# Rework of where the last projection weights' high halves sit in `UP_EVEN`, with a new load, consume and refetch order for the first expert's up rows

A Trainium2 kernel in raw Bass, reviewed for correctness before it was run.

## The reference

~~~python
import math
import jax, jax.numpy as jnp
from jax import lax
import numpy as np
D_MODEL = 1024
BATCH = 1
SEQ = 256
DEPTH = 1
CONV_CH = 512
CONV_WIDTH = 31
N_HEADS = 8
HEAD_DIM = 64
ATTN_W = N_HEADS * HEAD_DIM
MOBA_BLOCK = 256
MOBA_TOPK = 3
Q_CHUNK = 128
N_EXPERTS = 32
TOP_K = 4
D_FF = D_MODEL
SWIGLU_LIMIT = 7.0
SWIGLU_ALPHA = 1.702
MOE_ROWS = 256
N_IN = 2 * CONV_CH + 3 * ATTN_W + 2 * D_MODEL
EPS = 1e-6
kernel_name = "hybrid_conformer_moba_moe_block"
def rms_norm(x, g):
    xf = x.astype(jnp.float32)
    y = xf * lax.rsqrt(jnp.mean(xf * xf, axis=-1, keepdims=True) + EPS)
    return (y * g.astype(jnp.float32)).astype(x.dtype)
def layer_norm(x, g, b):
    xf = x.astype(jnp.float32)
    mu = jnp.mean(xf, axis=-1, keepdims=True)
    var = jnp.mean(jnp.square(xf - mu), axis=-1, keepdims=True)
    y = (xf - mu) * lax.rsqrt(var + EPS)
    return (y * g.astype(jnp.float32) + b.astype(jnp.float32)).astype(x.dtype)
def alibi_slopes():
    return 2.0 ** (-8.0 * jnp.arange(1, N_HEADS + 1, dtype=jnp.float32) / N_HEADS)
def conformer_conv(u, dw, dw_b, ln_g, ln_b, w_o):
    a, g = jnp.split(u, 2, axis=-1)
    h = a * jax.nn.sigmoid(g)
    h = lax.conv_general_dilated(
        h, dw[:, None, :].astype(h.dtype), window_strides=(1,),
        padding=[(CONV_WIDTH - 1, 0)],
        dimension_numbers=("NWC", "WIO", "NWC"),
        feature_group_count=CONV_CH) + dw_b
    h = jax.nn.silu(layer_norm(h, ln_g, ln_b))
    return h @ w_o
def moba_attention(q, k, v, q_g, k_g):
    B, S = q.shape[0], q.shape[1]
    q = rms_norm(q, q_g).transpose(0, 2, 1, 3)
    k = rms_norm(k, k_g).transpose(0, 2, 1, 3)
    v = v.transpose(0, 2, 1, 3)
    nb = -(-S // MOBA_BLOCK)
    pad = nb * MOBA_BLOCK - S
    k = jnp.pad(k, ((0, 0), (0, 0), (0, pad), (0, 0)))
    v = jnp.pad(v, ((0, 0), (0, 0), (0, pad), (0, 0)))
    kb = k.reshape(B, N_HEADS, nb, MOBA_BLOCK, HEAD_DIM)
    vb = v.reshape(B, N_HEADS, nb, MOBA_BLOCK, HEAD_DIM)
    kmean = jnp.mean(kb, axis=3)
    topk = min(MOBA_TOPK, nb)
    slopes = alibi_slopes()
    scale = HEAD_DIM ** -0.5
    bi = jnp.arange(B)[:, None, None, None]
    hi = jnp.arange(N_HEADS)[None, :, None, None]
    blk_ids = jnp.arange(nb)
    kpos = jnp.arange(MOBA_BLOCK)
    def chunk(c):
        t0 = c * Q_CHUNK
        qc = lax.dynamic_slice_in_dim(q, t0, Q_CHUNK, axis=2)
        t = t0 + jnp.arange(Q_CHUNK)
        own = t0 // MOBA_BLOCK
        gate = jnp.einsum("bhqd,bhnd->bhqn", qc, kmean).astype(jnp.float32)
        gate = jnp.where(blk_ids < own, gate, -jnp.inf)
        _, sel = lax.top_k(gate, topk)
        sel_ok = sel < own
        ks = kb[bi, hi, sel]
        vs = vb[bi, hi, sel]
        s_past = jnp.einsum("bhqd,bhqrkd->bhqrk", qc, ks).astype(jnp.float32) * scale
        dist_past = (t[None, None, :, None, None] - (sel[..., None] * MOBA_BLOCK + kpos)).astype(jnp.float32)
        s_past = s_past - slopes[None, :, None, None, None] * dist_past
        s_past = jnp.where(sel_ok[..., None], s_past, -jnp.inf)
        ko = lax.dynamic_index_in_dim(kb, own, axis=2, keepdims=False)
        vo = lax.dynamic_index_in_dim(vb, own, axis=2, keepdims=False)
        s_own = jnp.einsum("bhqd,bhkd->bhqk", qc, ko).astype(jnp.float32) * scale
        dist_own = t[:, None] - (own * MOBA_BLOCK + kpos)[None, :]
        s_own = jnp.where(dist_own[None, None] >= 0,
                          s_own - slopes[None, :, None, None] * dist_own.astype(jnp.float32)[None, None],
                          -jnp.inf)
        s = jnp.concatenate([s_past.reshape(B, N_HEADS, Q_CHUNK, topk * MOBA_BLOCK), s_own], axis=-1)
        p = jax.nn.softmax(s, axis=-1).astype(v.dtype)
        p_past = p[..., :topk * MOBA_BLOCK].reshape(B, N_HEADS, Q_CHUNK, topk, MOBA_BLOCK)
        p_own = p[..., topk * MOBA_BLOCK:]
        return (jnp.einsum("bhqrk,bhqrkd->bhqd", p_past, vs)
                + jnp.einsum("bhqk,bhkd->bhqd", p_own, vo))
    out = lax.map(chunk, jnp.arange(S // Q_CHUNK))
    return out.transpose(1, 0, 3, 2, 4).reshape(B, S, ATTN_W)
def moe_ffn(xf, w_router, b_router, w_ug, b_ug, w_down, b_down):
    T = xf.shape[0]
    logits = (xf @ w_router + b_router).astype(jnp.float32)
    top_v, top_i = lax.top_k(logits, TOP_K)
    gates = jax.nn.softmax(top_v, axis=-1)
    n_assign = T * TOP_K
    flat_e = top_i.reshape(-1)
    flat_t = jnp.arange(n_assign, dtype=jnp.int32) // TOP_K
    flat_g = gates.reshape(-1)
    order = jnp.argsort(flat_e)
    se = flat_e[order]
    counts = jnp.bincount(flat_e, length=N_EXPERTS)
    starts = jnp.cumsum(counts) - counts
    padded = (counts + MOE_ROWS - 1) // MOE_ROWS * MOE_ROWS
    pad_end = jnp.cumsum(padded)
    pad_start = pad_end - padded
    dest = pad_start[se] + jnp.arange(n_assign) - starts[se]
    n_blocks = -(-n_assign // MOE_ROWS) + N_EXPERTS
    n_rows = n_blocks * MOE_ROWS
    row_tok = jnp.zeros((n_rows,), jnp.int32).at[dest].set(flat_t[order])
    row_gate = jnp.zeros((n_rows,), jnp.float32).at[dest].set(flat_g[order])
    blk_e = jnp.minimum(jnp.searchsorted(pad_end, jnp.arange(n_blocks) * MOE_ROWS, side="right"),
                        N_EXPERTS - 1)
    def run(args):
        tok, g, e = args
        h = xf[tok] @ w_ug[e] + b_ug[e]
        a = jnp.minimum(h[:, :D_FF], SWIGLU_LIMIT)
        lin = jnp.clip(h[:, D_FF:], -SWIGLU_LIMIT, SWIGLU_LIMIT)
        act = a * jax.nn.sigmoid(SWIGLU_ALPHA * a) * (lin + 1.0)
        y = act @ w_down[e] + b_down[e]
        return y * g[:, None].astype(y.dtype)
    ys = lax.map(run, (row_tok.reshape(n_blocks, MOE_ROWS),
                       row_gate.reshape(n_blocks, MOE_ROWS), blk_e))
    return jnp.zeros_like(xf).at[row_tok].add(ys.reshape(n_rows, -1))
def setup_inputs(seed: int = 0) -> dict:
    key = jax.random.key(seed)
    ks = jax.random.split(key, 20)
    L, D, C, A, E, F = DEPTH, D_MODEL, CONV_CH, ATTN_W, N_EXPERTS, D_FF
    n = jax.random.normal
    f32 = jnp.float32
    return {
        "x": n(ks[0], (BATCH, SEQ, D), f32),
        "norm1_g": 1.0 + 0.01 * n(ks[1], (L, D), f32),
        "w_in": n(ks[2], (L, D, N_IN), f32) * D ** -0.5,
        "b_gates": 0.01 * n(ks[3], (L, 2 * D), f32),
        "conv_dw": n(ks[4], (L, CONV_WIDTH, C), f32) * CONV_WIDTH ** -0.5,
        "conv_dw_b": 0.01 * n(ks[5], (L, C), f32),
        "conv_ln_g": 1.0 + 0.01 * n(ks[6], (L, C), f32),
        "conv_ln_b": 0.01 * n(ks[7], (L, C), f32),
        "w_conv_out": n(ks[8], (L, C, D), f32) * C ** -0.5,
        "q_norm_g": 1.0 + 0.01 * n(ks[9], (L, HEAD_DIM), f32),
        "k_norm_g": 1.0 + 0.01 * n(ks[10], (L, HEAD_DIM), f32),
        "w_attn_out": n(ks[11], (L, A, D), f32) * A ** -0.5,
        "w_out": n(ks[12], (L, D, D), f32) * D ** -0.5,
        "norm2_g": 1.0 + 0.01 * n(ks[13], (L, D), f32),
        "w_router": n(ks[14], (L, D, E), f32) * D ** -0.5,
        "b_router": 0.01 * n(ks[15], (L, E), f32),
        "w_up_gate": n(ks[16], (L, E, D, 2 * F), f32) * D ** -0.5,
        "b_up_gate": 0.01 * n(ks[17], (L, E, 2 * F), f32),
        "w_down": n(ks[18], (L, E, F, D), f32) * F ** -0.5,
        "b_down": 0.01 * n(ks[19], (L, E, D), f32),
    }
def reference(x, norm1_g, w_in, b_gates, conv_dw, conv_dw_b, conv_ln_g, conv_ln_b, w_conv_out,
              q_norm_g, k_norm_g, w_attn_out, w_out, norm2_g, w_router, b_router,
              w_up_gate, b_up_gate, w_down, b_down):
    B, S, D = x.shape
    h = x
    c1 = 2 * CONV_CH
    c2 = c1 + ATTN_W
    c3 = c2 + ATTN_W
    c4 = c3 + ATTN_W
    for l in range(DEPTH):
        u = rms_norm(h, norm1_g[l])
        proj = u @ w_in[l]
        y_conv = conformer_conv(proj[..., :c1], conv_dw[l], conv_dw_b[l],
                                conv_ln_g[l], conv_ln_b[l], w_conv_out[l])
        q = proj[..., c1:c2].reshape(B, S, N_HEADS, HEAD_DIM)
        k = proj[..., c2:c3].reshape(B, S, N_HEADS, HEAD_DIM)
        v = proj[..., c3:c4].reshape(B, S, N_HEADS, HEAD_DIM)
        y_attn = moba_attention(q, k, v, q_norm_g[l], k_norm_g[l]) @ w_attn_out[l]
        g = jax.nn.sigmoid(proj[..., c4:] + b_gates[l])
        mixed = g[..., :D] * y_conv + g[..., D:] * y_attn
        h = h + mixed @ w_out[l]
        u2 = rms_norm(h, norm2_g[l]).reshape(B * S, D)
        h = h + moe_ffn(u2, w_router[l], b_router[l], w_up_gate[l], b_up_gate[l],
                        w_down[l], b_down[l]).reshape(B, S, D)
    return h
_drawn_inputs = setup_inputs
def setup_inputs(seed=0):
    import zlib
    import numpy as np
    out = dict(_drawn_inputs(seed))
    spreads = {}
    factors = {'norm1_g': 2.987,
     'b_gates': 8.0,
     'conv_dw_b': 8.72,
     'conv_ln_g': 68.217,
     'conv_ln_b': 76.35,
     'q_norm_g': 22.674,
     'k_norm_g': 8.0,
     'b_router': 10.332,
     'b_up_gate': 25.768,
     'b_down': 95.153,
     'norm2_g': 12.052}
    for name, (base, spread) in spreads.items():
        noise = np.random.default_rng([zlib.crc32(name.encode()), seed]).standard_normal(out[name].shape)
        drawn = base * np.exp(spread * noise) if base else spread * noise
        out[name] = __import__('jax').numpy.asarray(drawn.astype(out[name].dtype))
    for name, factor in factors.items():
        out[name] = (out[name] * factor).astype(out[name].dtype)
    return out
~~~

## The kernel before

This version passed the check below.

Parts that the change does not touch are left out, as marked.

~~~python
import concourse.bass as bass
from concourse import mybir
from contextlib import ExitStack
F32 = mybir.dt.float32
F32R = mybir.dt.float32r
I32 = mybir.dt.int32
U32 = mybir.dt.uint32
ALU = mybir.AluOpType
ACT = mybir.ActivationFunctionType
AX = mybir.AxisListType
P = 128
T = 256
MT = T // P
D = 1024
KD = D // P
CC = 512
KC = CC // P
TAPS = 31
WARM = 13
HEADS = 8
HD = 64
E = 32
TOPK = 4
FF = 1024
LIMIT = 7.0
ALPHA = 1.702
EPS = 1e-6
SLOTS = 32
REP = P // SLOTS
WIDE = 64
MAX_TILES = T // SLOTS
ITEMS = TOPK * T // SLOTS + E
T_FIRST, T_EXPERT, T_TILE, T_ORDER = 0, E + 1, E + 1 + ITEMS, E + 1 + 2 * ITEMS
T_LEAD = T_ORDER + E
TABLE = T_LEAD + 1
WIDE_FIRST, WIDE_EVERY = 7, 4
GROUPS = 9
UPS = 2
DOWNS = 1
DOWNK = KD // DOWNS
UPK = KD // UPS
FAR = 1e30
LARGEST = 3e38
def hybrid_block(nc, x, norm1_g, w_in, b_gates, conv_dw, conv_dw_b, conv_ln_g, conv_ln_b, w_conv_out,
                 q_norm_g, k_norm_g, w_attn_out, w_out, norm2_g, w_router, b_router,
                 w_up_gate, b_up_gate, w_down, b_down, out):
    ctx = ExitStack()
    with ctx:
        def sb(name, shape, dt=F32):
            return ctx.enter_context(nc.sbuf_tensor(name, shape, dt))
        def sem(name):
            return ctx.enter_context(nc.semaphore(name))
        def sb_placed(name, columns):
            t = sb(name, [P, columns])
            return t, nc.sbuf_base - 4 * columns
        UP_EVEN, EVEN_AT = sb_placed("up_even", KD * 2 * FF)
        UP_ODD, ODD_AT = sb_placed("up_odd", KD * 2 * FF)
        DOWN_EVEN, DOWN_AT = sb_placed("down_even", KD * D)
        DOWN_ODD, ODD_DOWN_AT = sb_placed("down_odd", KD * D)
        up = [r[:, :].rearrange("p (k n) -> p k n", k=KD) for r in (UP_EVEN, UP_ODD)]
        down = [r[:, :].rearrange("p (k n) -> p k n", k=KD) for r in (DOWN_EVEN, DOWN_ODD)]
        REG_U, REG_E = DOWN_ODD[:, 0:2048], DOWN_ODD[:, 4096:8192]
        E_AT = ODD_DOWN_AT + 4 * 4096
        REG_H = sb("reg_h", [P, 2048])
        REG_M = sb("reg_m", [P, 1280])
        REG_R = sb("reg_r", [P, 1152])
        slots = [REG_E, DOWN_EVEN[:, 0:4096], DOWN_EVEN[:, 4096:8192]]
        def part(name, at, column, n):
            return nc.alloc_sbuf_tensor_at(name, [P, n], F32R, offset=at + 4 * column)
        w_lo = [part("w_lo0", E_AT, 0, 4096), part("w_lo1", DOWN_AT, 0, 4096), part("w_lo2", DOWN_AT, 4096, 4096)]
        w_hi = [part("w_hi0", EVEN_AT, 0, 4096), part("w_hi1", EVEN_AT, 4096, 4096)]
        u_r = [[part(f"{n}{j}", EVEN_AT, 8192 + 2048 * j + 1024 * i, 1024)[:, :].rearrange("p (k t) -> p k t", k=KD // 2)
                for j in range(2)] for i, n in enumerate(("u_hi", "u_lo"))]
        cv_r = [u_r[i][1] for i in range(2)]
        m_r = [[part(f"{n}{j}", at, column + 512 * i, 512)[:, :].rearrange("p (k t) -> p k t", k=2)
# ... lines 76 to 113 left out
        ACT_A, ACT_B, ACT_C = [REG_M[:, 256 * i:256 * i + 256] for i in range(3)]
        actT = REG_R[:, 896:1152].rearrange("p (r s) -> p r s", r=KD)
        XT = REG_R[:, 0:KD * SLOTS].rearrange("p (k s) -> p k s", k=KD)
# ... lines 117 to 171 left out
        bank = [ctx.enter_context(nc.psum_tensor(f"bank{i}", [P, 512], F32)) for i in range(8)]
        UP, ROWS, GA, YB = bank[0:4]
        GT = ROWS[2 * E:4 * E, T:2 * T]
        def up_columns(a, k, q):
            return up[a][:, k, :].rearrange("p (g f) -> p g f", g=2)[:, :, 256 * q:256 * q + 256]
        S_BANKS, T_BANK, O_BANK = bank[4:6], bank[6], bank[7]
        PAR_BANK, RSTD_BANK = bank[4:6]
        PARTS = bank[6:8]
        COUNTS = ROWS[0:E, 2 * E:2 * E + 1]
        MEAN_BANK, VAR_BANK = bank[4:6]
        acc = bank[4:8]
        def sems(names):
            return [sem(n) for n in names.split()]
        g0_rest = sem("g0_rest")
        par_in, g1_in, small_in, bup_in, bdown_in, out_sem = sems("par_in g1_in small_in bup_in bdown_in out_sem")
        x_in = [sem(f"x_in{m}") for m in range(MT)]
        half_in = [[sem(f"half_in{s}_{b}") for b in range(2)] for s in range(2)]
        first_half_used = sem("first_half_used")
        g0_in = [sem(f"g0_in{c}") for c in range(4)]
        up_in = [[sem(f"up_in{a}_{c}") for c in range(UPS)] for a in range(2)]
        up_row = [sem(f"up_row{k}") for k in range(2)]
        first_row = [sem(f"first_row{k}") for k in range(7)]
        last_up = [sem(f"last_up{c}") for c in range(UPK)]
        last_in = [sem(f"last_in{c}") for c in range(5)]
        down_in = [[sem(f"down_in{a}_{c}") for c in range(DOWNS)] for a in range(2)]
        pool_const, expert_const = sems("pool_const expert_const")
        act_step, dve_step, pool_step = sems("act_step dve_step pool_step")
        bank_full = [sem(f"bank_full{i}") for i in range(4)]
        bank_free = [sem(f"bank_free{i}") for i in range(4)]
        ssx, rstd_ready, rstd_row, u_ready, par_full, par_ready = sems("ssx rstd_ready rstd_row u_ready par_full par_ready")
        w_hi_ready, w_lo_ready, u_hi_ready, u_lo_ready = sems("w_hi_ready w_lo_ready u_hi_ready u_lo_ready")
        mix_hi, mix_lo, cv_hi, cv_lo, o_hi = sems("mix_hi mix_lo cv_hi cv_lo o_hi")
        q_copied, qk_std, rqk_ready, qk_scaled, qkT_full, qkT_ready = sems("q_copied qk_std rqk_ready qk_scaled qkT_full qkT_ready")
        s_full, nmx_ready, exp_done, rsm_ready = sems("s_full nmx_ready exp_done rsm_ready")
        p_scaled, t_full, t_read, pv_done, o_read = sems("p_scaled t_full t_read pv_done o_read")
        a_ready, cv_done, csum_ready, norm_ready, cT_ready = sems("a_ready cv_done csum_ready norm_ready cT_ready")
# ... lines 208 to 214 left out
        xt_ready, scattered_left, scattered, hotT_full, hotT_ready = sems("xt_ready scattered_left scattered hotT_full hotT_ready")
        up_done = [sem(f"up_done{c}") for c in range(UPS)]
        down_left = sem("down_left")
        down_done = [sem(f"down_done{c}") for c in range(DOWNS)]
        clip_ready, lin_ready, sigm_ready, act_ready, actT_ready = sems("clip_ready lin_ready sigm_ready act_ready actT_ready")
        y_high, y_ready, moe_step = sems("y_high y_ready moe_step")
        out_first, out_second = sems("out_first out_second")
        block = ctx.enter_context(nc.Block())
        win = w_in.rearrange("(p k) n -> p k n", k=KD)
        ATT_W, CONV_W, OUT_W = GROUPS, GROUPS + 1, GROUPS + 2
        watt = w_attn_out.rearrange("(k p) n -> p k n", p=P)
        wconv = w_conv_out.rearrange("(k p) n -> p k n", p=P)
        wout = w_out.rearrange("(k p) n -> p k n", p=P)
        def half_source(i, b):
            ks, ns = slice(4 * b, 4 * b + 4), slice(512 * b, 512 * b + 512)
            if i < GROUPS:
                return win[:, ks, 512 * i:512 * i + 512]
            if i < OUT_W:
                return (watt, wconv)[i - ATT_W][:, :, ns]
            k = 4 * (i - OUT_W) + 2 * b
            return wout[:, k:k + 2, :]
        def place(i):
            return 1 + (i - 1) % 2 if i else 0
        def high(i):
            return w_hi[1 if i > OUT_W else i % 2]
        def w_whole(i):
            return [t.rearrange("p (k n) -> p k n", k=KD) for t in (high(i)[:, :], w_lo[place(i)][:, :], slots[place(i)])]
        def w_half(i, b):
            return [t[:, 2048 * b:2048 * b + 2048].rearrange("p (k n) -> p k n", k=4 if i < OUT_W else 2)
                    for t in (high(i), w_lo[place(i)], slots[place(i)])]
        def w_split(i, b):
            if i == 0:
                return [t[:, :, 256 * b:256 * b + 256] for t in w_whole(i)]
            return w_half(i, b)
        def arrived(eng, i, b):
            eng.wait_ge(half_in[(i - 1) % 2][b], 16 * ((i + 1) // 2))
        U_XT = 0
        U_G = U_XT + 4
        def group_use(i, b):
            return U_G + 2 * i + b
        U_ATT = U_G + 2 * GROUPS
        U_CONV = U_ATT + 4
        U_OUT = U_CONV + 4
        U_U2T = U_OUT + 4
        U_LOG = U_U2T + 4
        U_TAB = U_LOG + 1
        U_WIDE = U_TAB + 2
        U_KEYS = U_TAB + 3
        U_TURN = U_TAB + 6
        U_ENDS = U_TAB + 7
        U_ITEMS = U_TAB + 10
        SCORES = 2
        EXPS = SCORES + 1
        LAST_USE = [group_use(i, 1) for i in range(GROUPS)] + [U_ATT + 3, U_CONV + 3]
        def full(eng, u):
            eng.wait_ge(bank_full[u % 4], u // 4 + 1)
        def freed(eng, u):
            eng.wait_ge(bank_free[u % 4], u // 4 + 1)
        def used(eng, i):
            full(eng, LAST_USE[i])
        def half_used(eng, i, b):
            if b == 1 or i < 2:
# ... lines 277 to 287 left out
        def _(sp):
# ... lines 289 to 294 left out
            def load_up(a, c, e):
                n = 4 * FF
                sp.dma_start(up_part(a, c, n), w_up_gate[e, :, :].rearrange("(p k) n -> p (k n)", k=KD)[:, n * c:n * c + n]
                             ).then_inc(up_in[a][c // 2], 16)
            def load_up_rows(a, first, end, e):
                n = 2 * FF
                sp.dma_start((UP_EVEN, UP_ODD)[a][:, n * first:n * end],
                             w_up_gate[e, :, :].rearrange("(p k) n -> p (k n)", k=KD)[:, n * first:n * end]
                             ).then_inc(up_in[a][first // UPK], 16)
            def load_down(a, first, end, e):
                n = 2 * D
                sp.dma_start((DOWN_EVEN, DOWN_ODD)[a][:, n * first:n * end],
                             w_down[e, :, :].rearrange("(p r) n -> p (r n)", r=KD)[:, n * first:n * end]
                             ).then_inc(down_in[a][0], 16)
            def load_down_columns(a, first, end, e):
                sp.dma_start((DOWN_EVEN, DOWN_ODD)[a][:, first:end],
                             w_down[e, :, :].rearrange("(p r) n -> p (r n)", r=KD)[:, first:end]
                             ).then_inc(down_in[a][0], 16)
            def load_first_row(k, first=0, end=2 * FF):
                n = 2 * FF
                sp.dma_start(UP_EVEN[:, n * k + first:n * k + end],
                             w_up_gate[0, :, :].rearrange("(p k) n -> p (k n)", k=KD)[:, n * k + first:n * k + end]
                             ).then_inc(first_row[k], 16)
            def load_half(i, b):
                if i >= 3:
                    half_used(sp, i - 2, b)
                sp.dma_start(w_half(i, b)[2], half_source(i, b)).then_inc(half_in[(i - 1) % 2][b], 16)
            def load_parameters():
# ... lines 323 to 331 left out
                sp.dma_start(wr[:], w_router.rearrange("(p k) n -> p k n", k=KD)).then_inc(small_in, 16)
            first = w_whole(0)[2]
            for c in range(4):
                sp.dma_start(first[:, 2 * c:2 * c + 2, 0:256], win[:, 2 * c:2 * c + 2, 0:256]).then_inc(g0_in[c], 16)
            sp.dma_start(first[:, :, 256:512], win[:, :, 256:512]).then_inc(g0_rest, 16)
            for i in (1, 2):
                for b in range(2):
                    load_half(i, b)
            load_parameters()
            used(sp, 0)
            load_down(1, 1, 4, 1)
            sp.dma_start(up_part(0, 3, 4 * FF), w_up_gate[0, :, :].rearrange("(p k) n -> p (k n)", k=KD)[:, 12 * FF:16 * FF]
                         ).then_inc(first_row[6], 16)
            for i in range(3, CONV_W):
                for b in range(2):
                    load_half(i, b)
                if i in (3, 4):
                    load_up_rows(1, 3 + i, 4 + i, 1)
                if i == 5:
                    for q in range(4):
                        sp.dma_start(bup[q * E:(q + 1) * E, :].rearrange("e (g f) -> e g f", g=2),
                                     b_up_gate.rearrange("e (g h f) -> e g h f", g=2, h=4)[:, :, q, :]).then_inc(bup_in, 16)
            load_half(CONV_W, 0)
            load_first_row(4)
            load_half(CONV_W, 1)
            sp.wait_ge(pv_done, HEADS)
            sp.wait_ge(cv_done, 1)
            load_up(1, 2, 1)
            for b in range(2):
                load_half(OUT_W, b)
            load_up_rows(1, 2, 3, 1)
            sp.wait_ge(cv_lo, 2)
            load_up_rows(1, 3, 4, 1)
            for b in range(2):
                load_half(OUT_W + 1, b)
                load_first_row(b)
            sp.wait_ge(mix_ready, 4)
            load_up_rows(1, 0, 1, 1)
            sp.wait_ge(mix_lo, 4)
            load_down(1, 0, 1, 1)
            out_used(sp, 0)
            load_down(0, 0, 1, 0)
            out_used(sp, 1)
            load_up_rows(1, 1, 2, 1)
            load_down(0, 1, 2, 0)
            out_used(sp, 2)
            load_first_row(2)
            load_down(0, 2, 3, 0)
            load_first_row(5, 0, FF)
            sp.wait_ge(out_eighth, 1)
            load_first_row(3, 0, FF)
            load_down_columns(0, 6 * D, 7 * D, 0)
            out_used(sp, 3)
            load_first_row(3, FF, 2 * FF)
            load_first_row(5, FF, 2 * FF)
            load_down_columns(0, 7 * D, 8 * D, 0)
            def expert_of(t):
                return sp.value_load(cum[0:1, bass.ds(t + T_ORDER, 1)], min_val=0, max_val=E - 1)
            def items_before(t):
                return sp.value_load(cum[0:1, bass.ds(t + T_FIRST, 1)], min_val=1, max_val=ITEMS - 1)
            def fetch_up(a, e, items):
                n = UPK * 2 * FF
                for c in range(UPS):
                    sp.wait_ge(up_done[c], items)
                    sp.dma_start(up_part(a, c, n), w_up_gate[bass.ds(e, 1), :, :].rearrange("e (p k) n -> p (e k n)", k=KD)[:, n * c:n * c + n]
                                 ).then_inc(up_in[a][c], 16)
            def fetch_third_up(a, items):
                n = 2 * FF
                for first, end, c, done in ((0, 1, 0, up_row[0]), (1, 2, 0, up_row[1]), (2, 4, 0, up_done[0]),
                                            (4, 6, 1, up_done[1]), (6, 8, 1, up_done[1])):
                    sp.wait_ge(done, items)
                    sp.dma_start((UP_EVEN, UP_ODD)[a][:, n * first:n * end],
                                 w_up_gate[2, :, :].rearrange("(p k) n -> p (k n)", k=KD)[:, n * first:n * end]
                                 ).then_inc(up_in[a][c], 16)
            def fetch_down(a, e, items):
                n = DOWNK * D
                for c in range(DOWNS):
                    sp.wait_ge(down_done[c], items)
                    sp.dma_start(down_part(a, c, n), w_down[bass.ds(e, 1), :, :].rearrange("e (p r) n -> p (e r n)", r=KD)[:, n * c:n * c + n]
                                 ).then_inc(down_in[a][c], 16)
            def fetch_last_up(a, e, items):
                n = 2 * FF
                src = w_up_gate[bass.ds(e, 1), :, :].rearrange("e (p k) n -> p (e k n)", k=KD)
                sp.wait_ge(up_done[0], items)
                sp.dma_start(up_part(a, 0, UPK * n), src[:, 0:UPK * n]).then_inc(up_in[a][0], 16)
                sp.wait_ge(up_done[1], items)
                for c in range(UPK):
                    sp.dma_start(up_part(a, UPK + c, n), src[:, n * (UPK + c):n * (UPK + c + 1)]).then_inc(last_up[c], 16)
            def fetch_last_down(a, e, items):
                n = 2 * D
                sp.wait_ge(down_done[DOWNS - 1], items)
                src = w_down[bass.ds(e, 1), :, :].rearrange("e (p r) n -> p (e r n)", r=KD)
                for c in range(3):
                    sp.dma_start(down_part(a, c, n), src[:, n * c:n * c + n]).then_inc(last_in[c], 16)
                for half in range(2):
                    pair = [t.rearrange("p (r n) -> p r n", r=2)[:, :, 512 * half:512 * half + 512]
                            for t in (down_part(a, 3, n), src[:, 3 * n:4 * n])]
                    sp.dma_start(pair[0], pair[1]).then_inc(last_in[3 + half], 16)
            def fetch(t, a, down, up=fetch_up):
                items = items_before(t - 1)
                e = expert_of(t)
                up(a, e, items)
                down(a, e, items)
            sp.wait_ge(lead_ready, 1)
            lead = sp.value_load(cum[0:1, T_LEAD:T_LEAD + 1], min_val=1, max_val=ITEMS - 1)
# ... lines 437 to 492 left out
        def _(act):
# ... lines 494 to 504 left out
            nc.scalar.activation(st[:, 2:4], st[:, 0:2], ACT.Sqrt, bias=epst[:], scale=1.0 / D).then_inc(ssx, 1)
            def weights_high(i, b):
                if i == 0:
                    act.wait_ge(g0_rest, 16)
# ... lines 509 to 559 left out
            for i in range(16):
# ... lines 561 to 588 left out
                c, odd = divmod(i - EXPS - 4, 2)
                if 0 <= c < KC and not odd:
                    act.wait_ge(pv_done, 2 * c + 2)
                    nc.scalar.activation(ao_r[0][:, c, :], O_BANK[:, 0:T], ACT.Identity).then_inc(o_hi, 1)
                if i % 4 >= 2 and i < 12:
                    gate_bank(2 * (i // 4) + i % 2, ACT.Identity)
                if i in (3, 5, 7, 9):
                    b = (3, 5, 7, 9).index(i)
                    weights_high(7 + b // 2, b % 2)
                if i == 12:
                    for b in range(2):
                        weights_high(ATT_W, b)
            for b in range(6):
                freed(act, group_use(5, b))
            nc.scalar.activation(gates[:, 0:12, :], gates[:, 0:12, :], ACT.Sigmoid).then_inc(gates_ready, 1)
            gate_bank(6, ACT.Sigmoid)
            gate_bank(7, ACT.Sigmoid)
            weights_high(CONV_W, 0)
            act.wait_ge(var_full, 1)
            nc.scalar.activation(st[:, 8:10], VAR_BANK[:, 0:MT], ACT.Sqrt, bias=epst[:], scale=1.0 / CC).then_inc(conv_std, 1)
            for c in range(KC):
                if c % 2 == 0:
                    act.wait_ge(norm_ready, c // 2 + 1)
                nc.scalar.activation(cv[:, c, :], xc[:, c, :], ACT.Silu, bias=lnb[:, c:c + 1], scale=lng[:, c:c + 1]).then_inc(cT_ready, 1)
            for b in range(2):
                act.wait_ge(cT_ready, 2 * b + 2)
                nc.scalar.activation(cv_r[0][:, 2 * b:2 * b + 2, :], cv[:, 2 * b:2 * b + 2, :], ACT.Identity).then_inc(cv_hi, 1)
            weights_high(CONV_W, 1)
            full(act, U_ATT + 3)
            for b in range(2):
                weights_high(OUT_W, b)
            for b in range(4):
                act.wait_ge(mix_ready, b + 1)
                if b == 2:
                    full(act, U_CONV + 3)
                nc.scalar.activation(m_r[0][b], mixT[:, 2 * b:2 * b + 2, :], ACT.Identity).then_inc(mix_hi, 1)
            for b in range(2):
                out_used(act, b)
                weights_high(OUT_W + 1, b)
            step(nc.scalar.activation(st[:, 14:15], epst[:], ACT.Sqrt))
            def turned_half(m):
                u = U_U2T + 2 * m + 1
                full(act, u)
                nc.scalar.activation(u2T[:, 4:8, :], bank[u % 4][:].rearrange("p (a b) -> p a b", a=4),
                                     ACT.Identity).then_inc(bank_free[u % 4], 1)
            for m in range(MT):
                freed(act, U_OUT + m)
                step(nc.scalar.activation(junk2[:, 512:1024], hx[:, m, 0:512], ACT.Square, accum_out=st[:, 22 + m:23 + m]))
                step(nc.scalar.activation(st[:, 20 + m:21 + m], st[:, 22 + m:23 + m], ACT.Identity, bias=epst[:], scale=1.0 / D))
                freed(act, U_OUT + 2 + m)
                step(nc.scalar.activation(junk2[:, 512:1024], hx[:, m, 512:1024], ACT.Square, accum_out=st[:, 12 + m:13 + m]))
# ... lines 640 to 654 left out
            for half in range(2):
                act.dma_start(bdown[half * E:(half + 1) * E, :], b_down[:, 512 * half:512 * half + 512]).then_inc(bdown_in, 16)
            items = act.value_load(cum[0:1, E:E + 1], min_val=1, max_val=ITEMS - 1)
            with act.Fori(0, items) as n:
                act.wait_ge(clip_ready, n + 1)
# ... lines 660 to 662 left out
                for half, done in enumerate((down_left, down_done[DOWNS - 1])):
                    act.wait_ge(done, n + 1)
                    r = slice(half * 64, half * 64 + 64)
                    nc.scalar.activation(ys[0:64, half, :], YB[r, :], ACT.Identity, scale=gslot[r, :]).then_inc(y_high, 1)
            for half, done in enumerate((scattered_left, scattered)):
                act.wait_ge(done, items + 1)
                nc.scalar.activation(outs[:, 0, 512 * half:512 * half + 512], acc[half][:], ACT.Identity).then_inc(out_first, 1)
                act.wait_ge(out_first, half + 1)
                act.dma_start(out[0:P, 512 * half:512 * half + 512], outs[:, 0, 512 * half:512 * half + 512]).then_inc(out_sem, 16)
        @block.vector
        def _(dve):
            steps = [0]
            def done(ins):
                steps[0] += 1
                ins.then_inc(dve_step, 1)
                return steps[0]
            def step(ins):
                dve.wait_ge(dve_step, done(ins))
            nc.vector.memset(hotT[:].bitcast(F32), 0.0).then_inc(hotT_ready, 1)
            dve.wait_ge(g1_in, 16)
# ... lines 683 to 722 left out
            landed = [0] * KC
            def taps(first, end, channels=range(KC)):
                for w in range(first, end):
                    for c in channels:
# ... lines 727 to 825 left out
            def att_mix(b):
                u = U_ATT + b
                full(dve, u)
                nc.vector.tensor_tensor(mixT[:, 2 * b:2 * b + 2, :], bank[u % 4][:].rearrange("p (a b) -> p a b", a=2),
                                        gates[:, 8 + 2 * b:10 + 2 * b, :], ALU.mult).then_inc(bank_free[u % 4], 1)
# ... lines 831 to 836 left out
            for b in range(1, 4):
                att_mix(b)
            weights_low(CONV_W, 1)
            weights_low(OUT_W, 0)
            def mix_add(b):
                u = U_CONV + b
                full(dve, u)
                if b >= 1:
                    dve.wait_ge(mix_ready, b)
                nc.vector.tensor_tensor(prod, bank[u % 4][:].rearrange("p (a b) -> p a b", a=2),
                                        gates[:, 2 * b:2 * b + 2, :], ALU.mult).then_inc(bank_free[u % 4], 1)
                freed(dve, u)
                freed(dve, U_ATT + b)
                nc.vector.tensor_tensor(mixT[:, 2 * b:2 * b + 2, :], mixT[:, 2 * b:2 * b + 2, :], prod, ALU.add).then_inc(mix_ready, 1)
            def mix_low(b):
                dve.wait_ge(mix_hi, b + 1)
                nc.vector.tensor_tensor(m_r[1][b], mixT[:, 2 * b:2 * b + 2, :], m_r[0][b].bitcast(F32),
                                        ALU.subtract).then_inc(mix_lo, 1)
            mix_add(0)
            mix_add(1)
            mix_low(0)
            mix_add(2)
            mix_low(1)
            weights_low(OUT_W, 1)
            mix_add(3)
            mix_low(2)
            mix_low(3)
            for b in range(2):
                weights_low(OUT_W + 1, b)
            def add_to_h(n, m):
                u = U_OUT + 2 * n + m
                full(dve, u)
                hs = hx[:, m, n * 512:(n + 1) * 512]
                nc.vector.tensor_tensor(hs, hs, bank[u % 4][:], ALU.add).then_inc(bank_free[u % 4], 1)
            def build_hot(slot, e):
                for m in range(MT):
                    nc.vector.tensor_scalar(hot[:, m, :], slot, pos[:, m, e], st[:, 6 + m:7 + m], ALU.is_equal, ALU.mult).then_inc(hot_built, 1)
            def build_rest(slot, e):
                for m in range(MT):
                    nc.vector.tensor_scalar(hotg[:, m, :].rearrange("p (r s) -> p r s", r=REP),
# ... lines 877 to 879 left out
            def build_sel(e):
                nc.vector.tensor_scalar(sel[:], quarter_of[:], pick[:, e], None, ALU.mult).then_inc(sel_ready, 1)
            done(nc.vector.memset(lg[:, :, E:E + 4], -LARGEST))
            done(nc.vector.memset(top[:, :, 1, 0:4], -LARGEST))
            dve.wait_ge(pool_const, 14)
            build_sel(slice(0, 1))
            def copy_parts(m):
                dve.wait_ge(parts_full, m + 1)
                nc.vector.tensor_copy(parts[:, m, :], PARTS[m][:, 0:P]).then_inc(parts_copied, 1)
            def turned_half(m):
                u = U_U2T + 2 * m
                full(dve, u)
                nc.vector.tensor_copy(u2T[:, 0:4, :], bank[u % 4][:].rearrange("p (a b) -> p a b", a=4)).then_inc(bank_free[u % 4], 1)
            add_to_h(0, 0)
# ... lines 894 to 981 left out
            with dve.Fori(0, items) as n:
                build_rest(slot_of(n), bass.ds(expert_of(n), 1))
                following = expert_of(n + 1)
                build_hot(slot_of(n + 1), bass.ds(following, 1))
                dve.wait_ge(up_done[0], n + 1)
                build_sel(bass.ds(following, 1))
                dve.wait_ge(up_done[UPS - 1], n + 1)
                nc.vector.tensor_scalar(ACT_A, UP[:, 0:256], LIMIT, None, ALU.min).then_inc(clip_ready, 1)
                nc.vector.tensor_scalar(ACT_C, UP[:, 256:512], LIMIT, -LIMIT, ALU.min, ALU.max).then_inc(lin_ready, 1)
# ... lines 991 to 1009 left out
            for half, done in enumerate((scattered_left, scattered)):
                dve.wait_ge(done, items + 1)
                nc.vector.tensor_copy(outs[:, 1, 512 * half:512 * half + 512], acc[2 + half][:]).then_inc(out_second, 1)
        @block.tensor
        def _(pe):
# ... lines 1015 to 1166 left out
            def attend(c):
# ... lines 1168 to 1176 left out
                for i, r in enumerate(pair):
                    mm(O_BANK[r, P:T], v[i][1], pT[i][:, 2, :], start=False, stop=True).then_inc(pv_done, 1)
            def qk_transposes():
                pe.wait_ge(qk_scaled, 2)
# ... lines 1181 to 1235 left out
            for b in range(4):
                branch(CONV_W, U_CONV, cv_r, b, (lambda k: pe.wait_ge(cv_lo, k // 2 + 1)) if b == 0 else None)
            for j in range(3):
                split(OUT_W + j // 2, j % 2)
# ... lines 1240 to 1306 left out
            pe.wait_ge(tab_ready, MT)
            mm(tb[:, E:2 * E], tri[:], msk[:, 1, :], start=False, stop=True).then_inc(bank_full[U_TAB % 4], 1)
            claim(U_WIDE)
            mm(COUNTS, msk[:, 0, :], ones[:, 0:1], start=True, stop=False)
            mm(COUNTS, msk[:, 1, :], ones[:, 0:1], start=False, stop=True).then_inc(counts_full, 1)
            freed(pe, U_LOG)
            pe.wait_ge(hot_built, MT)
# ... lines 1314 to 1322 left out
            def order_experts():
                freed(pe, U_KEYS)
                o = bank[U_TURN % 4]
                mm(o[0:E, 0:1], at_turn[:, 0:E], exp_col[:, 0:1], start=True, stop=True)
                mm(o[0:E, 1:2], at_turn[:, 0:E], exp_col[:, 2:3], start=True, stop=False)
                mm(o[0:E, 1:2], at_turn[:, 1:E + 1], exp_col[:, 1:2], start=False, stop=True)
                mm(o[0:1, 64:64 + E], exp_col[:, 1:2], at_turn[:, 0:E], start=True, stop=True).then_inc(bank_full[U_TURN % 4], 1)
            def gates_turned(m):
# ... lines 1331 to 1334 left out
            def add_tiles():
                pe.wait_ge(turn_copied, 1)
                claim(U_ENDS)
                mm(bank[U_ENDS % 4][0:E, 0:1], tri[0:E, 0:E], tiles, start=True, stop=False)
                mm(bank[U_ENDS % 4][0:E, 0:1], ident[0:E, 0:E], tiles, start=False, stop=True).then_inc(bank_full[U_ENDS % 4], 1)
            def list_tiles():
                pe.wait_ge(order_ready, 1)
                ib = bank[U_ITEMS % 4]
                mm(ib[0:1, 0:E + 1], tiles, tri[0:E, 0:E + 1], start=True, stop=True)
                freed(pe, U_ENDS)
                mm(ib[0:1, 64:64 + ITEMS], jump, past, start=True, stop=True)
                mm(ib[0:1, 128:128 + ITEMS], tiles, past, start=True, stop=True).then_inc(bank_full[U_ITEMS % 4], 1)
            def turn_gates():
                pe.wait_ge(gate_ready, MT)
                gates_turned(0)
                gates_turned(1).then_inc(gt_full, 1)
            table_steps = {0: rank_experts, 1: order_experts, 2: add_tiles, 3: list_tiles, 4: turn_gates}
            def scatter(n):
                for half, done in enumerate((scattered_left, scattered)):
                    pe.wait_ge(y_ready, 2 * n + 1 + half)
                    for m in range(MT):
                        ins = mm(acc[2 * m + half][:], hotT[:, m, :], ys[:, half, :], start=False, stop=False, skip_group_check=True)
                    ins.then_inc(done, 1)
            def up_landed(a, c, pair):
                return 16 * pair + ((32, 16), (64, 48))[a][c]
            def tile(n, a, pair, first=False, last=False):
                if last:
                    pe.wait_ge(clip_ready, n)
                    pe.wait_ge(lin_ready, n)
                    bias(n)
                pe.wait_ge(xt_ready, n + 1)
                for k in range(KD):
                    if last and k >= UPK:
                        pe.wait_ge(last_up[k - UPK], 16)
                    elif first and k < 7:
                        pe.wait_ge(first_row[k], 32 if k in (3, 5) else 16)
                    elif not first and k % UPK == 0:
                        pe.wait_ge(up_in[a][k // UPK], up_landed(a, k // UPK, pair))
                    for q in range(REP):
                        ins = mm(UP[q * SLOTS:(q + 1) * SLOTS, :], XT[:, k, :], up_columns(a, k, q),
                                 start=False, stop=(k == KD - 1), skip_group_check=True)
                    if k % UPK == UPK - 1:
                        ins.then_inc(up_done[k // UPK], 1)
                    elif first and k < 2:
                        ins.then_inc(up_row[k], 1)
                    if first and k in table_steps:
                        table_steps[k]()
                pe.wait_ge(hotT_ready, n + 1)
                scatter(n)
                pe.wait_ge(rest_built, 2 * MT * n + 2 * MT)
                for m in range(MT):
                    nc.tensor.transpose(GA[:, m * P:(m + 1) * P], hotg[:, m, :], ident[:])
                mm(GA[:, T:T + 1], hotg[:, 0, :], gcur[:, 0:1], start=True, stop=False)
                mm(GA[:, T:T + 1], hotg[:, 1, :], gcur[:, 1:2], start=False, stop=True).then_inc(hotT_full, 1)
                pe.wait_ge(hot_built, MT * n + 2 * MT)
                if first:
                    pe.wait_ge(gt_copied, 1)
                gather(ROWS)
                def next_bias():
                    pe.wait_ge(clip_ready, n + 1)
                    pe.wait_ge(lin_ready, n + 1)
                    bias(n + 1)
# ... lines 1397 to 1399 left out
                if not last:
                    pe.wait_ge(down_in[a][0], 16 * pair + (32 if a == 1 else 80))
                order = [(r, half) for r in range(KD - 2) for half in range(2)] + [(r, half) for half in range(2) for r in (KD - 2, KD - 1)]
                for r, half in order:
                    if last and r % 2 == 0 and (half == 0 or r == KD - 2):
                        pe.wait_ge(last_in[r // 2 + (half if r == KD - 2 else 0)], 16)
                    row = (2 * half + r % 2) * SLOTS
                    ins = mm(YB[row:row + SLOTS, :], actT[:, r, :], down[a][:, r, half * 512:(half + 1) * 512],
                             start=(r < 2), stop=(r >= KD - 2), skip_group_check=True)
                    if (r, half) == (KD - 1, 0):
                        ins.then_inc(down_left, 1)
                ins.then_inc(down_done[DOWNS - 1], 1)
            def tiles_of(e, a, pair, last=False):
                first = pe.value_load(cum[0:1, bass.ds(e, 1)], min_val=0, max_val=ITEMS - 1)
                end = pe.value_load(cum[0:1, bass.ds(e + 1, 1)], min_val=1, max_val=ITEMS - 1)
                with pe.Fori(first, end) as n:
# ... lines 1416 to 1434 left out
            items = pe.value_load(cum[0:1, E:E + 1], min_val=1, max_val=ITEMS - 1)
            pe.wait_ge(hotT_ready, items + 1)
            scatter(items)
_INS = ["x", "norm1_g", "w_in", "b_gates", "conv_dw", "conv_dw_b", "conv_ln_g", "conv_ln_b", "w_conv_out",
        "q_norm_g", "k_norm_g", "w_attn_out", "w_out", "norm2_g", "w_router", "b_router",
        "w_up_gate", "b_up_gate", "w_down", "b_down"]
def kernel(**inputs):
# ... lines 1442 to 1446 left out
    for name in _INS:
# ... lines 1448 to 1450 left out
        args.append(nc.dram_tensor("in_" + name, a.shape, mybir.dt.from_np(a.dtype), kind="ExternalInput").ap())
    result = nc.dram_tensor("out_0", (T, D), F32, kind="ExternalOutput").ap()
# ... lines 1453 to 1456 left out
~~~

## The change

The first expert's up/gate rows should arrive earlier, so the first MoE tile waits less. Moving the high part of the second half of `w_conv_out` off `w_hi[0]` frees row 1 of `UP_EVEN` as soon as group 8 is done. The first tile then consumes rows in the order `FIRST_ROWS`, and the third expert's rows are fetched back in that same order. Waits on the Activation and Vector engines are moved to match the new places.

~~~diff
--- before.py
+++ after.py
@@ -36,8 +36,9 @@
 WIDE_FIRST, WIDE_EVERY = 7, 4
 GROUPS = 9
 UPS = 2
 DOWNS = 1
+FIRST_ROWS = 0, 1, 4, 6, 7, 3, 5, 2
 DOWNK = KD // DOWNS
 UPK = KD // UPS
 FAR = 1e30
 LARGEST = 3e38
@@ -188,9 +189,9 @@
         half_in = [[sem(f"half_in{s}_{b}") for b in range(2)] for s in range(2)]
         first_half_used = sem("first_half_used")
         g0_in = [sem(f"g0_in{c}") for c in range(4)]
         up_in = [[sem(f"up_in{a}_{c}") for c in range(UPS)] for a in range(2)]
-        up_row = [sem(f"up_row{k}") for k in range(2)]
+        up_row = {j: sem(f"up_row{j}") for j in (0, 1, 2, 4, 5, 6)}
         first_row = [sem(f"first_row{k}") for k in range(7)]
         last_up = [sem(f"last_up{c}") for c in range(UPK)]
         last_in = [sem(f"last_in{c}") for c in range(5)]
         down_in = [[sem(f"down_in{a}_{c}") for c in range(DOWNS)] for a in range(2)]
@@ -234,15 +235,19 @@
             k = 4 * (i - OUT_W) + 2 * b
             return wout[:, k:k + 2, :]
         def place(i):
             return 1 + (i - 1) % 2 if i else 0
-        def high(i):
-            return w_hi[1 if i > OUT_W else i % 2]
         def w_whole(i):
-            return [t.rearrange("p (k n) -> p k n", k=KD) for t in (high(i)[:, :], w_lo[place(i)][:, :], slots[place(i)])]
+            return [t.rearrange("p (k n) -> p k n", k=KD) for t in (w_hi[i % 2][:, :], w_lo[place(i)][:, :], slots[place(i)])]
+        def high_half(i, b):
+            if i < CONV_W:
+                return w_hi[i % 2][:, 2048 * b:2048 * b + 2048]
+            column = 0 if (i == CONV_W) == (b == 1) else 2048
+            return w_hi[0][:, 0:2048] if (i, b) == (CONV_W, 0) else w_hi[1][:, column:column + 2048]
         def w_half(i, b):
-            return [t[:, 2048 * b:2048 * b + 2048].rearrange("p (k n) -> p k n", k=4 if i < OUT_W else 2)
-                    for t in (high(i), w_lo[place(i)], slots[place(i)])]
+            half = slice(2048 * b, 2048 * b + 2048)
+            return [t.rearrange("p (k n) -> p k n", k=4 if i < OUT_W else 2)
+                    for t in (high_half(i, b), w_lo[place(i)][:, half], slots[place(i)][:, half])]
         def w_split(i, b):
             if i == 0:
                 return [t[:, :, 256 * b:256 * b + 256] for t in w_whole(i)]
             return w_half(i, b)
@@ -353,19 +358,20 @@
                                      b_up_gate.rearrange("e (g h f) -> e g h f", g=2, h=4)[:, :, q, :]).then_inc(bup_in, 16)
             load_half(CONV_W, 0)
             load_first_row(4)
             load_half(CONV_W, 1)
+            load_first_row(1)
             sp.wait_ge(pv_done, HEADS)
             sp.wait_ge(cv_done, 1)
             load_up(1, 2, 1)
             for b in range(2):
                 load_half(OUT_W, b)
             load_up_rows(1, 2, 3, 1)
             sp.wait_ge(cv_lo, 2)
             load_up_rows(1, 3, 4, 1)
-            for b in range(2):
-                load_half(OUT_W + 1, b)
-                load_first_row(b)
+            load_half(OUT_W + 1, 0)
+            load_first_row(0)
+            load_half(OUT_W + 1, 1)
             sp.wait_ge(mix_ready, 4)
             load_up_rows(1, 0, 1, 1)
             sp.wait_ge(mix_lo, 4)
             load_down(1, 0, 1, 1)
@@ -374,16 +380,16 @@
             out_used(sp, 1)
             load_up_rows(1, 1, 2, 1)
             load_down(0, 1, 2, 0)
             out_used(sp, 2)
-            load_first_row(2)
+            load_first_row(3)
             load_down(0, 2, 3, 0)
             load_first_row(5, 0, FF)
             sp.wait_ge(out_eighth, 1)
-            load_first_row(3, 0, FF)
+            load_first_row(2, 0, FF)
             load_down_columns(0, 6 * D, 7 * D, 0)
             out_used(sp, 3)
-            load_first_row(3, FF, 2 * FF)
+            load_first_row(2, FF, 2 * FF)
             load_first_row(5, FF, 2 * FF)
             load_down_columns(0, 7 * D, 8 * D, 0)
             def expert_of(t):
                 return sp.value_load(cum[0:1, bass.ds(t + T_ORDER, 1)], min_val=0, max_val=E - 1)
@@ -396,14 +402,16 @@
                     sp.dma_start(up_part(a, c, n), w_up_gate[bass.ds(e, 1), :, :].rearrange("e (p k) n -> p (e k n)", k=KD)[:, n * c:n * c + n]
                                  ).then_inc(up_in[a][c], 16)
             def fetch_third_up(a, items):
                 n = 2 * FF
-                for first, end, c, done in ((0, 1, 0, up_row[0]), (1, 2, 0, up_row[1]), (2, 4, 0, up_done[0]),
-                                            (4, 6, 1, up_done[1]), (6, 8, 1, up_done[1])):
-                    sp.wait_ge(done, items)
+                for j, k in enumerate(FIRST_ROWS):
+                    if k == 6:
+                        continue
+                    sp.wait_ge(up_row[j] if j in up_row else up_done[j // UPK], items)
+                    first, end = (6, 8) if k == 7 else (k, k + 1)
                     sp.dma_start((UP_EVEN, UP_ODD)[a][:, n * first:n * end],
                                  w_up_gate[2, :, :].rearrange("(p k) n -> p (k n)", k=KD)[:, n * first:n * end]
-                                 ).then_inc(up_in[a][c], 16)
+                                 ).then_inc(up_in[a][k // UPK], 16)
             def fetch_down(a, e, items):
                 n = DOWNK * D
                 for c in range(DOWNS):
                     sp.wait_ge(down_done[c], items)
@@ -612,16 +620,17 @@
                 nc.scalar.activation(cv[:, c, :], xc[:, c, :], ACT.Silu, bias=lnb[:, c:c + 1], scale=lng[:, c:c + 1]).then_inc(cT_ready, 1)
             for b in range(2):
                 act.wait_ge(cT_ready, 2 * b + 2)
                 nc.scalar.activation(cv_r[0][:, 2 * b:2 * b + 2, :], cv[:, 2 * b:2 * b + 2, :], ACT.Identity).then_inc(cv_hi, 1)
+            full(act, U_ATT + 1)
             weights_high(CONV_W, 1)
             full(act, U_ATT + 3)
-            for b in range(2):
-                weights_high(OUT_W, b)
+            weights_high(OUT_W, 0)
             for b in range(4):
                 act.wait_ge(mix_ready, b + 1)
                 if b == 2:
                     full(act, U_CONV + 3)
+                    weights_high(OUT_W, 1)
                 nc.scalar.activation(m_r[0][b], mixT[:, 2 * b:2 * b + 2, :], ACT.Identity).then_inc(mix_hi, 1)
             for b in range(2):
                 out_used(act, b)
                 weights_high(OUT_W + 1, b)
@@ -856,10 +865,10 @@
             mix_add(1)
             mix_low(0)
             mix_add(2)
             mix_low(1)
+            mix_add(3)
             weights_low(OUT_W, 1)
-            mix_add(3)
             mix_low(2)
             mix_low(3)
             for b in range(2):
                 weights_low(OUT_W + 1, b)
@@ -1355,31 +1364,31 @@
                     for m in range(MT):
                         ins = mm(acc[2 * m + half][:], hotT[:, m, :], ys[:, half, :], start=False, stop=False, skip_group_check=True)
                     ins.then_inc(done, 1)
             def up_landed(a, c, pair):
-                return 16 * pair + ((32, 16), (64, 48))[a][c]
+                return 16 * pair + ((48, 32), (64, 48))[a][c]
             def tile(n, a, pair, first=False, last=False):
                 if last:
                     pe.wait_ge(clip_ready, n)
                     pe.wait_ge(lin_ready, n)
                     bias(n)
                 pe.wait_ge(xt_ready, n + 1)
-                for k in range(KD):
+                for j, k in enumerate(FIRST_ROWS if first else range(KD)):
                     if last and k >= UPK:
                         pe.wait_ge(last_up[k - UPK], 16)
                     elif first and k < 7:
-                        pe.wait_ge(first_row[k], 32 if k in (3, 5) else 16)
+                        pe.wait_ge(first_row[k], 32 if k in (2, 5) else 16)
                     elif not first and k % UPK == 0:
                         pe.wait_ge(up_in[a][k // UPK], up_landed(a, k // UPK, pair))
                     for q in range(REP):
                         ins = mm(UP[q * SLOTS:(q + 1) * SLOTS, :], XT[:, k, :], up_columns(a, k, q),
-                                 start=False, stop=(k == KD - 1), skip_group_check=True)
-                    if k % UPK == UPK - 1:
-                        ins.then_inc(up_done[k // UPK], 1)
-                    elif first and k < 2:
-                        ins.then_inc(up_row[k], 1)
-                    if first and k in table_steps:
-                        table_steps[k]()
+                                 start=False, stop=(j == KD - 1), skip_group_check=True)
+                    if j % UPK == UPK - 1:
+                        ins.then_inc(up_done[j // UPK], 1)
+                    elif first and j in up_row:
+                        ins.then_inc(up_row[j], 1)
+                    if first and j in table_steps:
+                        table_steps[j]()
                 pe.wait_ge(hotT_ready, n + 1)
                 scatter(n)
                 pe.wait_ge(rest_built, 2 * MT * n + 2 * MT)
                 for m in range(MT):
~~~

## The check

The check is the build for the chip, then a run in the instruction-level simulator with its race detector on. The run must end, and the outputs must be finite and agree with the reference within bounds. The ways it can end:

A. it passes
B. a data race: two accesses to the same memory (SBUF, PSUM or DRAM) that nothing orders, a PSUM bank conflict among them
C. a semaphore race: a wait that different increments can meet, or an increment or clear that is not ordered with a wait and can change what the wait sees
D. deadlock or hang: instructions wait on each other for ever, whether the build finds the cycle, the simulator stops, or the run times out
E. NaN or inf turns up in an output or on the way
F. wrong values: finite, but they differ from the reference by more than the check allows
G. a read of memory that was never written or still holds another tile's data, or an access out of bounds
H. the build refuses the kernel: no space, an operand or instruction that the hardware rules do not allow, or a check of the builder such as low-precision accumulation
I. the chip stops the program with an error

## The review, before the run

`UP_EVEN` row k is columns 2048k to 2048k+2047. `w_hi[0]` is therefore rows 0 and 1, and `w_hi[1]` is rows 2 and 3. The indices are `ATT_W` = 9, `CONV_W` = 10 and `OUT_W` = 11.

**Least trusted: `column = 0 if (i == CONV_W) == (b == 1) else 2048`.** Evaluated case by case:
- (10,0) takes the special case, row 0.
- (10,1): True == True, column 0, row 2.
- (11,0): False == False, column 0, row 2.
- (11,1): column 2048, row 3.
- (12,0): row 2.
- (12,1): row 3.

The second conv half and the first `w_out` half therefore share row 2. The waits assume otherwise. The Activation engine runs `full(act, U_ATT + 1)`, `weights_high(CONV_W, 1)`, `full(act, U_ATT + 3)`, `weights_high(OUT_W, 0)`.

`U_ATT + 3` proves only that `ATT_W` half 1 (row 3) has been consumed. It says nothing about `U_CONV + 2` and `U_CONV + 3`, whose matmuls read `CONV_W` half 1 from row 2. `full(act, U_CONV + 3)` comes only later, before `weights_high(OUT_W, 1)`, which goes to row 3.

The arrival of `OUT_W` half 0 does not help. `load_half(OUT_W, 0)` waits through `half_used(sp, 9, 0)`, `pv_done` and `cv_done`, and none of these is the conv projection. The engines run independently and only semaphores order them (the Trainium skill, "Trainium Architecture — The Big Picture").

So the Activation write to row 2 is unordered with two readers:
- The tensor engine's conv matmuls for b = 2 and 3.
- The Vector engine's `weights_low(CONV_W, 1)`, which needs the high part to form the low part and runs only after `att_mix(3)`.

Part of `weights_high` is not shown. A wait there on the group two back would cover `ATT_W`, not `CONV_W`.

**Second collision from the same mapping.** After `out_used(sp, 2)`, SP now issues `load_first_row(3)`. Use 2 is (12,0), which this formula puts in row 2. Row 3 holds (12,1), which is not consumed until use 3. The DMA can overwrite those weights while the tensor engine still needs them. The waits and the new row order fit a mapping where b = 0 takes column 2048 and b = 1 takes column 0 for both `w_out` groups. The formula gives the opposite.

**Checked and found safe**
- `load_first_row(1)` follows `load_half(CONV_W, 1)`, which waits for group 8's half 1, the last user of row 1.
- `load_first_row(0)` follows `load_half(OUT_W + 1, 0)`, which waits for `CONV_W` half 0, the owner of row 0.
- `CONV_W` half 1 may overwrite `ATT_W` half 0 in row 2: `U_ATT + 1` covers both blocks that use it.
- `first_row` counts: rows 2 and 5 arrive in two DMAs and wait for 32; the others wait for 16. Row 7 rides on `first_row[6]`, and 6 precedes 7 in `FIRST_ROWS`.
- `fetch_third_up`: rows 0, 1, 3, 2 give `up_in[0][0]` 64. Row 4, rows 6–7 and row 5 give `up_in[0][1]` 48. For pair 1, `up_landed` gives 16+48 = 64 and 16+32 = 48.
- Refetch waits: each row waits on the position j where it was consumed. Rows 6–7 wait on `up_row[4]`, after both. Row 2, the last, waits on `up_done[1]`.
- `up_row` keys 0, 1, 2, 4, 5, 6 match the tensor engine's `elif`; positions 3 and 7 increment `up_done`.
- `table_steps` keyed by j run at the same positions as before, and `stop` moves to the last position. Row order changes only summation order.
- No cycle from moving `mix_add(3)`: it needs `full(U_CONV + 3)` and `mix_ready` 3. The Activation engine needs the same before `weights_high(OUT_W, 1)`. Then `weights_low(OUT_W, 1)` follows. The order of `w_hi_ready` and `w_lo_ready` increments is unchanged.
- Four more semaphores, and no shape or dtype change.

Values could also come out badly wrong, since conv weights would be replaced by `w_out` weights. The race detector should report the unordered accesses first.

Chances: A 4%, B 87%, C 1%, D 2%, E 0.5%, F 4%, G 0.5%, H 0.5%, I 0.5%.
Forecast: B

## The result

The version failed with a data race.

~~~text
RaceCondition: Single-core race (core 0)
WRITE(w_hi1_53) without proper synchronization with prior op READ(w_hi1_53) which is DVE instruction #230, but this WRITE is only synchronized with DVE instructions through #222.
Prior Instruction I-1293 : DVE TensorTensor wait:S[w_hi_ready]>=21 out=[dt.float32r@w_lo2_51_set+2048:[[4096, 128], [1, 2048]]] in=[dt.float32@down_even_set+6144:[[8192, 128], [1, 2048]], dt.float32@w_hi1_53_set:[[4096, 128], [1, 2048]]] op=AluOpType.subtract  update:S[w_lo_ready]++1
Current Instruction I-763 : ACT Activation wait:S[half_in0_0]>=96 out=[dt.float32r@w_hi1_53_set:[[4096, 128], [1, 2048]]] in=[dt.float32@down_even_set:[[8192, 128], [1, 2048]], 0, 1, 0] func=ActivationFunctionType.Identity  update:S[w_hi_ready]++1
~~~

## The repair

A later version passed the same check. Against the failing version:

~~~diff
--- before.py
+++ after.py
@@ -235,20 +235,22 @@
             k = 4 * (i - OUT_W) + 2 * b
             return wout[:, k:k + 2, :]
         def place(i):
             return 1 + (i - 1) % 2 if i else 0
         def w_whole(i):
             return [t.rearrange("p (k n) -> p k n", k=KD) for t in (w_hi[i % 2][:, :], w_lo[place(i)][:, :], slots[place(i)])]
         def high_half(i, b):
             if i < CONV_W:
                 return w_hi[i % 2][:, 2048 * b:2048 * b + 2048]
-            column = 0 if (i == CONV_W) == (b == 1) else 2048
-            return w_hi[0][:, 0:2048] if (i, b) == (CONV_W, 0) else w_hi[1][:, column:column + 2048]
+            if (i, b) == (CONV_W, 0):
+                return w_hi[0][:, 0:2048]
+            column = 2048 * (1 - b)
+            return w_hi[1][:, column:column + 2048]
         def w_half(i, b):
             half = slice(2048 * b, 2048 * b + 2048)
             return [t.rearrange("p (k n) -> p k n", k=4 if i < OUT_W else 2)
                     for t in (high_half(i, b), w_lo[place(i)][:, half], slots[place(i)][:, half])]
         def w_split(i, b):
             if i == 0:
                 return [t[:, :, 256 * b:256 * b + 256] for t in w_whole(i)]
             return w_half(i, b)
         def arrived(eng, i, b):
~~~

## Why

**The fault.** The cause is one line in `high_half`:

`column = 0 if (i == CONV_W) == (b == 1) else 2048`

`CONV_W` is 10 and `OUT_W` is 11. For (10, 1) both sides are True, so the column is 0. For (11, 0) both sides are False, which are also equal, so the column is 0 again. The second half of the conv projection and the first half of `w_out` therefore share columns 0 to 2047 of `w_hi[1]`. Before the change they could not meet, because `high(10)` was `w_hi[0]`.

**Matching the message.**
- The prior instruction is `weights_low(CONV_W, 1)`. Its raw input is `down_even` at 6144: `place(10)` is 2, `slots[2]` starts at 4096, and half 1 adds 2048. It reads `w_hi1` from offset 0.
- The current instruction is `weights_high(OUT_W, 0)`. Its wait `half_in0_0` >= 96 fits (i - 1) % 2 = 0, b = 0 and 16 * ((i + 1) // 2) = 96, so i = 11. It reads `down_even` from 0, which is `slots[1]`, and writes `w_hi1` from offset 0.

**Why nothing orders them.** Before `weights_high(OUT_W, 0)` the Activation engine runs `full(act, U_ATT + 3)`. That proves the attention projection has been consumed, so the old contents of columns 2048 to 4095 of `w_hi[1]` (`ATT_W` half 1) are free. On the Vector engine, `weights_low(CONV_W, 1)` stands after the loop of `att_mix(b)` up to 3, and `att_mix(3)` itself waits for `U_ATT + 3`. The Activation wait can thus be met while the Vector read is still to come. The tool says the same: the write is ordered after Vector instructions only through #222, and the reader is #230.

**The repair.** `column = 2048 * (1 - b)` is the line that cures it.
- (10, 1) stays at column 0.
- (11, 0) goes to 2048, for which `U_ATT + 3` is the right wait.
- (11, 1) goes to 0, after `full(act, U_CONV + 3)`, which the failing version already had before `weights_high(OUT_W, 1)`.
- (12, 0) and (12, 1) follow at 2048 and 0.

No wait was added. The placement was brought into line with the waits, so this is a cure and not a silenced check. Writing the (`CONV_W`, 0) case as an `if` with its own return selects the same memory as before and plays no part.

**A second collision from the same line.** In the failing version (12, 1) lay at 2048, which is row 3 of `UP_EVEN`, while `load_first_row(3)` was issued after `out_used(sp, 2)` and before `out_used(sp, 3)`. By the code this DMA could overwrite weights still to be used. No run shows it: the printed message reports one race, and this is not it. The repaired mapping puts (12, 0) in row 3 and (12, 1) in row 2, which fits those waits.

The new row order, the `up_row` dictionary, the changed `up_landed` numbers and the moved `mix_add(3)` stand unchanged in the version that passed, so they were not at fault.

**Not settled.** The message does not say which instruction is #222. It does not show whether the tensor engine's conv matmuls would have been reported as well, or whether the values were already wrong in the failing run.

## On a chip

Yes by the code: the Activation engine can put `w_out` data over the high part of the second conv half before the Vector engine subtracts it or before the conv matmuls read it, which can give finite wrong values. This rests on the code and on the Trainium skill's "Trainium Architecture — The Big Picture", which says that engines run in parallel and that unsynchronised access to shared memory is a real hazard. No chip run is shown, and how often the overwrite would win there is unknown.

## The review in hindsight

The review was right in letter and cause. The deciding step was to evaluate the `column` expression for every pair (i, b) instead of reading it as a phrase: "(10,1): True == True, column 0, row 2" beside "(11,0): False == False, column 0, row 2".

It then asked what `full(act, U_ATT + 3)` proves and found that it covers `ATT_W` half 1 in row 3 and not `CONV_W` half 1 in row 2. Of the two readers it listed, the Vector engine's `weights_low(CONV_W, 1)` is the one the tool named. Its remark that the waits fit a mapping with b = 0 at column 2048 and b = 1 at column 0 is exactly the repair.

It was also right to close the count and refetch suspicions as safe, since those lines passed unchanged in the later version. The `load_first_row(3)` collision it described follows from the code, but no printed run reports it.

## What to carry to other kernels

When a change moves a buffer, tabulate the address formula for every index pair it serves, and set the previous occupant of each place beside the wait that guards the new write. An equality between two comparisons is also true when both are false, so evaluate that case explicitly. A wait that was right for the old occupant need not cover a new one: name every engine that still reads or writes the place, and look for what ahead of the new write proves each of those accesses complete, such as a wait on its semaphore increment.
